# A change to a kernel

A Trainium2 kernel in Tile for eight cores. Each change is traced through the code before it is run; then its result is given, and at the end why.

## The inputs

From the reference program:

~~~python
D_MODEL = 1024
BATCH = 1
SEQ = 1024
DEPTH = 1
CHUNK = 64
D_MIX = D_MODEL
POOL_W = D_MIX // 2
POOL_WINDOWS = (2, 4, 8, 16)
N_POOL = len(POOL_WINDOWS)
POOL_GROUP = POOL_W // N_POOL
ATT_W = D_MIX - POOL_W
N_HEADS = 8
HEAD_DIM = ATT_W // N_HEADS
LEFT_CHUNKS = 8
BAND = (LEFT_CHUNKS + 1) * CHUNK
MAX_REL = 128
N_REL = 2 * MAX_REL + 1
D_FF = 2816
CONV_K = 3
PLE_DIM = 256
IN_COLS = POOL_W + 3 * ATT_W
EPS = 1e-6
kernel_name = "hybrid_pool_chunkattn_convffn_ple"
_drawn_inputs = setup_float32
def setup_float32(seed: int = 0) -> dict:
    key = jax.random.key(0)
    ks = jax.random.split(key, 20)
    f32 = jnp.float32
    nrm = lambda k, shape, s: (jax.random.normal(k, shape, f32) * s).astype(f32)
    return {
        "x": nrm(ks[0], (BATCH, SEQ, D_MODEL), 1.0),
        "p": nrm(ks[1], (DEPTH, BATCH, SEQ, PLE_DIM), 1.0),
        "norm_mix_g": 1.0 + nrm(ks[2], (DEPTH, D_MODEL), 0.02),
        "w_in": nrm(ks[3], (DEPTH, D_MODEL, IN_COLS), D_MODEL ** -0.5),
        "pool_w": nrm(ks[4], (DEPTH, N_POOL, POOL_GROUP, POOL_GROUP), POOL_GROUP ** -0.5),
        "pool_b": nrm(ks[5], (DEPTH, POOL_W), 0.01),
        "pool_scale": 1.0 + nrm(ks[6], (DEPTH, POOL_W), 0.1),
        "rel_bias": nrm(ks[7], (DEPTH, N_HEADS, N_REL), 0.5),
        "w_out": nrm(ks[8], (DEPTH, D_MIX, D_MODEL), 0.5 * D_MIX ** -0.5),
        "norm_ffn_g": 1.0 + nrm(ks[9], (DEPTH, D_MODEL), 0.02),
        "w_up": nrm(ks[10], (DEPTH, D_MODEL, 2 * D_FF), D_MODEL ** -0.5),
        "conv_w": nrm(ks[11], (DEPTH, CONV_K, D_FF), CONV_K ** -0.5),
        "conv_b": nrm(ks[12], (DEPTH, D_FF), 0.01),
        "w_down": nrm(ks[13], (DEPTH, D_FF, D_MODEL), 0.5 * D_FF ** -0.5),
        "norm_ple_g": 1.0 + nrm(ks[14], (DEPTH, D_MODEL), 0.02),
        "w_ple_gate": nrm(ks[15], (DEPTH, D_MODEL, D_MODEL), D_MODEL ** -0.5),
        "b_ple_gate": nrm(ks[16], (DEPTH, D_MODEL), 0.01),
        "w_ple": nrm(ks[17], (DEPTH, PLE_DIM, D_MODEL), 0.5 * PLE_DIM ** -0.5),
        "final_g": 1.0 + nrm(ks[18], (D_MODEL,), 0.02),
    }
def setup_float32(seed=0):
    import zlib
    import numpy as np
    out = dict(_drawn_inputs(seed))
    spreads = {}
    factors = {'norm_mix_g': 8.0,
     'pool_b': 42.288,
     'rel_bias': 3.711,
     'norm_ffn_g': 6.795,
     'conv_b': 39.396,
     'norm_ple_g': 64.0,
     'b_ple_gate': 64.0,
     'final_g': 8.423,
     'p': 2.801,
     'w_ple_gate': 4.211,
     'w_ple': 2.81}
    for name, (base, spread) in spreads.items():
        noise = np.random.default_rng([zlib.crc32(name.encode()), seed]).standard_normal(out[name].shape)
        drawn = base * np.exp(spread * noise) if base else spread * noise
        out[name] = __import__('jax').numpy.asarray(drawn.astype(out[name].dtype))
    for name, factor in factors.items():
        out[name] = (out[name] * factor).astype(out[name].dtype)
    return out
def setup_inputs():
    return {k: jnp.asarray(v).astype(jnp.bfloat16) for k, v in setup_float32(0).items()}
~~~

## The kernel

This version passes the check below.

~~~python
import numpy as np
import ml_dtypes
import concourse.bass as bass
import concourse.tile as tile
from concourse import mybir
from concourse.replica_groups import get_cc_xor_peer_info
BF = mybir.dt.bfloat16
FP = mybir.dt.float16
F32 = mybir.dt.float32
I32 = mybir.dt.int32
ACT = mybir.ActivationFunctionType
ALU = mybir.AluOpType
AX = mybir.AxisListType
EPS = 1e-6
SYNC = mybir.DependencyInfo(mybir.DependencyClass.Sync, mybir.DependencyReason.DATA)
NEG = -1e30
WINDOWS = (2, 4, 8, 16)
def input_shard_spec():
    c8 = ("core_a", "core_b", "hbm")
    return {
        "rel_bias": (None, c8, None),
        "conv_w": (None, None, c8),
        "conv_b": (None, c8),
    }
def _pool_tables():
    tab = np.zeros((8, 128, 3, 128), np.float32)
    tp = np.arange(128)[:, None]
    t = np.arange(128)[None, :]
    for r in range(8):
        win = WINDOWS[r // 2]
        inside = (tp <= t) & (tp > t - win)
        eye = (tp == t).astype(np.float32)
        tab[r, :, 0] = inside / win - eye
        tab[r, :, 1] = ((tp - 128) > t - win) / win
        tab[r, :, 2] = inside / np.minimum(t + 1, win) - eye
    return tab.reshape(8, 128, 384).astype(ml_dtypes.bfloat16)
def _consts():
    c = np.zeros((128, 3, 128), np.float32)
    c[:, 0] = np.eye(128)
    c[:, 1] = np.eye(128)[::-1]
    c[:, 2] = 1.0
    return c.reshape(128, 384).astype(ml_dtypes.bfloat16)
def _aug():
    a = np.zeros((4, 1024), np.float32)
    half = (np.arange(1024) % 128) >= 64
    a[0] = 1.0
    a[1] = np.where(half, -60000.0, 0.0)
    a[2] = 1.0
    a[3] = np.where(half, 0.0, 60000.0)
    return a.astype(np.float16)
def kernel(tc, ins, outs):
    nc = tc.nc
    out = outs[0]
    tab_d = nc.inline_tensor(_pool_tables(), name="pool_tab")
    const_d = nc.inline_tensor(_consts(), name="const_tab")
    aug_d = nc.inline_tensor(_aug(), name="aug_tab")
    ext_d = nc.dram_tensor("ext_bias", [1, 512], BF)
    pid = nc.sync.partition_id()
    me = bass.ds(pid, 1)
    pid2 = nc.scalar.partition_id()
    DMA = nc.sync.dma_start
    DMA2 = nc.scalar.dma_start
    DMA3 = nc.gpsimd.dma_start
    with (
        tc.sbuf_pool(name="sb", bufs=1) as sb,
        tc.sbuf_pool(name="w2", bufs=2) as w2,
        tc.psum_pool(name="pp", bufs=1) as pp,
    ):
        n_ps = [0]
        def ps(shape, dt=F32):
            n_ps[0] += 1
            return pp.tile(shape, dt, name=f"ps{n_ps[0]}", tag="ps", bufs=4)
        def psS(shape, dt=F32):
            n_ps[0] += 1
            return pp.tile(shape, dt, name=f"psS{n_ps[0]}", tag="S", bufs=2)
        big = sb.tile([128, 8192], BF, name="big")
        bigv = big[:].rearrange("p (h k r i) -> p h k r i", h=2, r=8, k=8)
        xs = sb.tile([128, 2, 8, 64], BF, name="xs")
        rB = sb.tile([128, 2, 8, 64], F32, name="rB")
        r2B = sb.tile([128, 8, 64], F32, name="r2B")
        rs_own = sb.tile([128, 2, 64], F32, name="rs_own")
        msend = [sb.tile([128, 8, 64], BF, name=f"msend{h}") for h in range(2)]
        mrecv = [sb.tile([128, 8, 64], BF, name=f"mrecv{h}") for h in range(2)]
        hn = [sb.tile([128, 8, 64], BF, name=f"hn{h}") for h in range(2)]
        gsend = [[sb.tile([128, 8, 64], BF, name=f"gsend{h}{j}") for j in range(3)] for h in range(2)]
        grecv = [[sb.tile([128, 8, 64], BF, name=f"grecv{h}{j}") for j in range(3)] for h in range(2)]
        Wc = sb.tile([128, 8, 1024], BF, name="Wc")
        FN = (128, 128, 96)
        shared = [big[:], Wc[:], rB[:], r2B[:]] + [m[:] for m in mrecv] + [g[:] for hh in grecv for g in hh]
        with (
            tc.collective(replica_groups=[list(range(8))], shared_outs=shared, sems=26) as cc,
            tc.manual_schedule(),
        ):
            sems = list(cc.sems)
            si = 0
            def after(dma, ins):
                tc.add_manual_dep(dma.ins, ins.ins.name, SYNC, reason="load_order")
                return dma
            def send_all(dst, src, pat):
                nonlocal si
                n = cc.remote_dma_broadcast_einops(dst, src, remote_sem=sems[si], repeat=pat)
                cc.wait_inc(sems[si], n, acquire=[dst])
                si += 1
            def a2a(dst, src):
                nonlocal si
                n = cc.remote_dma_broadcast_einops(dst, src, remote_sem=sems[si], rearrange="R p S i -> S p R i")
                cc.wait_inc(sems[si], n, acquire=[dst])
                si += 1
            def rsqrt(dst, src, x, t):
                nc.vector.tensor_scalar(x, src, 1.0 / 1024, EPS, ALU.mult, ALU.add)
                nc.vector.tensor_scalar(dst.bitcast(I32), x.bitcast(I32), -0.5, float(0x5F3759DF), ALU.mult, ALU.add)
                for _ in range(2):
                    nc.vector.scalar_tensor_tensor(t, dst, -0.5, dst, ALU.mult, ALU.mult)
                    nc.vector.tensor_tensor(t, t, x, ALU.mult)
                    nc.vector.scalar_tensor_tensor(dst, t, 1.5, dst, ALU.add, ALU.mult)
            C3 = 0.375**0.5
            def rsqrt3(dst, src, x, t, between=None):
                nc.vector.tensor_scalar(x, src, 1.0 / 1024, EPS, ALU.mult, ALU.add)
                nc.vector.tensor_scalar(dst.bitcast(I32), x.bitcast(I32), -0.5, float(0x5F3759DF), ALU.mult, ALU.add)
                nc.vector.scalar_tensor_tensor(t, dst, C3, dst, ALU.mult, ALU.mult)
                nc.vector.tensor_tensor(t, t, x, ALU.mult)
                if between is not None:
                    between()
                nc.vector.scalar_tensor_tensor(t, t, -10.0 / 3.0 * C3, t, ALU.add, ALU.mult)
                return nc.vector.scalar_tensor_tensor(dst, t, 1.875, dst, ALU.add, ALU.mult)
            def bc(col, n=64):
                return col.unsqueeze(2).to_broadcast([128, col.shape[-1], n])
            warm = sb.tile([128, 2], F32, name="warm")
            nc.vector.memset(warm[:], 0.0)
            wz = w2.tile([128, 640], BF, name="wz", tag="PT")
            nc.vector.memset(wz[:], 0.0)
            nc.scalar.activation(warm[:, 0:1], warm[:, 1:2], ACT.Exp)
            QT = sb.tile([128, 1024], FP, name="QT")
            KTn = sb.tile([128, 1024], FP, name="KTn")
            KTf = sb.tile([128, 1024], FP, name="KTf", tag="ktf")
            sc = sb.tile([128, 1], BF, name="sc")
            nc.gpsimd.memset(sc[:], 1.0)
            nc.vector.memset(QT[64:128, :], 0.0)
            nc.vector.memset(KTf[64:128, :], 0.0)
            nc.vector.memset(KTn[64:128, :], 0.0)
            def warm_pe(n):
                z = ps([128, 512])
                for _ in range(n):
                    nc.tensor.matmul(z[:], lhsT=wz[:, 0:128], rhs=wz[:, 0:512], start=True, stop=True)
            cst = sb.tile([128, 384], BF, name="cst")
            DMA2(cst[:], const_d[:])
            ident, anti, ones = cst[:, 0:128], cst[:, 128:256], cst[:, 256:384]
            x_own = sb.tile([128, 1024], BF, name="x_own", tag="x_own")
            xv = ins["x"][0].rearrange("(h r t) d -> h r t d", h=2, r=8)
            DMA(x_own[0:64, :], xv[0, me].rearrange("o t d -> (o t) d"))
            DMA2(x_own[64:128, :], xv[1, bass.ds(pid2, 1)].rearrange("o t d -> (o t) d"))
            prm = sb.tile([8, 128], BF, name="prm")
            DMA2(prm[:], ins["norm_mix_g"].rearrange("o (k c) -> (o k) c", c=128))
            prmc = sb.tile([32, 128], BF, name="prmc")
            cvr = sb.tile([4, 352], BF, name="cvr")
            wqk = sb.tile([128, 8, 128], BF, name="wqk", tag="wqk")
            wvu = sb.tile([128, 8, 128], BF, name="wvu")
            wi = ins["w_in"][0].rearrange("(k p) c -> p k c", p=128)
            def load_in(dst, base, eng=DMA, p=pid):
                return eng(dst, wi[:, :, bass.ds(p * 64 + base, 64)])
            load_in(wqk[:, :, 0:64], 512)
            load_in(wqk[:, :, 64:128], 1024)
            wug = sb.tile([128, 8, 128], BF, name="wug")
            pwo = sb.tile([128, 64], BF, name="pwo")
            DMA(wug[:], wi[:, :, bass.ds((pid // 2) * 128, 128)])
            DMA(pwo[:], ins["pool_w"][0, bass.ds(pid // 2, 1), :, bass.ds((pid % 2) * 64, 64)].rearrange("o c d -> (o c) d"))
            DMA2(ext_d[0:1, 0:128], ins["rel_bias"][0, :, 129:257])
            rb = ins["rel_bias"][0, :, 256:257]
            DMA2(ext_d[0:1, 128:256].unsqueeze(2), bass.AP(tensor=rb.tensor, offset=rb.offset, ap=[[1, 1], [0, 128], [1, 1]]))
            wqkf = sb.tile([128, 8, 128], FP, name="wqkf", tag="wqkf")
            wvuf = sb.tile([128, 8, 128], FP, name="wvuf", tag="wvuf")
            ltab = sb.tile([128, 3, 128], BF, name="ltab")
            H = sb.tile([128, 2, 128], BF, name="H")
            rsrc = ins["rel_bias"][0, :, 1:2]
            gts = sb.tile([128, 3, 1032], BF, name="gts")
            DMA3(QT[64:66, :], aug_d[0:2, :])
            DMA3(KTf[64:66, :], aug_d[2:4, :])
            DMA3(sc[64:65, 0:1], ins["rel_bias"][0, :, 256:257])
            nc.gpsimd.memset(gts[:, :, 0:8], 0.0)
            identf = sb.tile([128, 128], F32, name="identf", tag="identf")
            nc.vector.tensor_copy(identf[:], ident)
            warm_pe(8)
            xT = ps([128, 8, 128], BF)
            for k in range(8):
                nc.tensor.transpose(xT[:, k, :], x_own[:, 128 * k : 128 * k + 128], ident)
            sqx = w2.tile([128, 1024], BF, name="sqx", tag="ct")
            ss = sb.tile([128, 2], F32, name="ss")
            nc.scalar.activation(sqx[:, 0:512], x_own[:, 0:512], ACT.Square, accum_out=ss[:, 0:1])
            nc.vector.scalar_tensor_tensor(sqx[:, 512:1024], x_own[:, 512:1024], 1.0, x_own[:, 512:1024], ALU.mult, ALU.mult, accum_out=ss[:, 1:2])
            for q in range(2):
                c = slice(4 * q, 4 * q + 4)
                nc.vector.tensor_copy(xs[:, 0, c], xT[:, c, 0:64])
                send_all(bigv[:, 0, c], xs[:, 0, c], "R p k i -> S p k R i")
            hsrc = ext_d[0:1, 0:256]
            rst1 = sb.tile([128, 1], F32, name="rst1")
            rsx1 = sb.tile([128, 1], F32, name="rsx1")
            rstd1 = sb.tile([128, 1], F32, name="rstd1")
            rstt1 = sb.tile([128, 1], F32, name="rstt1")
            prmT = sb.tile([128, 64], F32, name="prmT")
            gmix = prmT[:, 0:8]
            gffn, gple, gfin = prmT[:, 16:24], prmT[:, 24:32], prmT[:, 32:40]
            tpg = ps([128, 64], BF)
            nc.tensor.transpose(tpg[:, 0:8], prm[:], ident[0:8, 0:8])
            warm_pe(4)
            nc.scalar.copy(prmT[:, 0:8], tpg[:, 0:8])
            for k in range(5):
                nc.scalar.activation(wqkf[:, k, :], wqk[:, k, :], ACT.Copy, scale=gmix[:, k : k + 1])
            nc.vector.tensor_tensor(rst1[:], ss[:, 0:1], ss[:, 1:2], ALU.add)
            rsqrt(rstd1[:], rst1[:], rsx1[:], rstt1[:])
            wuT = sb.tile([128, 8, 128], BF, name="wuT", tag="vu")
            tpu = ps([128, 8, 128], BF)
            for k in range(8):
                nc.tensor.transpose(tpu[:, k, :], wug[:, k, :], ident)
            rsb = sb.tile([128, 128], F32, name="rsb", tag="rsb")
            nc.vector.tensor_copy(rsb[:], rstd1[:].to_broadcast([128, 128]))
            prs = ps([128, 128])
            nc.tensor.transpose(prs[:], rsb[:], identf[:])
            wr = nc.vector.tensor_copy(rs_own[:].rearrange("p h i -> p (h i)"), prs[:])
            nc.vector.tensor_tensor(wqkf[:, 5:8, :], wqk[:, 5:8, :], bc(gmix[:, 5:8], 128), ALU.mult)
            nc.scalar.copy(wuT[:], tpu[:])
            after(load_in(wvu[:, :, 64:128], 1536, DMA2, pid2), wr)
            nc.scalar.copy(xs[:, 1], xT[:, :, 64:128])
            after(DMA(H[:, 0, :], bass.AP(tensor=hsrc.tensor, offset=0, ap=[[1, 128], [1, 128]])), wr)
            DMA(H[:, 1, :], bass.AP(tensor=rsrc.tensor, offset=rsrc.offset, ap=[[1, 128], [1, 128]]))
            send_all(rB[:, 0], rs_own[:, 0], "R p i -> S p R i")
            pwu = ps([128, 8, 64])
            for k in range(8):
                nc.tensor.matmul(pwu[:, k, :], lhsT=wuT[:, k, :], rhs=pwo[:], start=True, stop=True)
            nc.vector.tensor_tensor(wvuf[:, :, 0:64], pwu[:], bc(gmix), ALU.mult)
            send_all(bigv[:, 1], xs[:, 1], "R p k i -> S p k R i")
            send_all(rB[:, 1], rs_own[:, 1], "R p i -> S p R i")
            nc.gpsimd.memset(H[0:64, 1, 0:64], NEG)
            nc.gpsimd.tensor_tensor(wvuf[:, :, 64:128], wvu[:, :, 64:128], bc(gmix), ALU.mult)
            after(DMA(ltab[:].rearrange("p a b -> p (a b)"), tab_d[me].rearrange("o p f -> (o p) f")), wr)
            psb = sb.tile([128, 2], BF, name="psb")
            colS = sb.tile([128, 1], F32, name="colS")
            colB = sb.tile([128, 1], F32, name="colB")
            for i, n in enumerate(["pool_scale", "pool_b"]):
                DMA(psb[0:64, i : i + 1], ins[n][:, bass.ds(pid * 64, 64)].rearrange("o (c u) -> (o c) u", u=1))
            after(DMA(Wc[0:64], ins["w_out"][0, 0:512].rearrange("(r p) d -> p r d", p=64)), wr)
            after(DMA(Wc[64:128], ins["w_out"][0, 512:1024].rearrange("(r p) d -> p r d", p=64)), wr)
            nc.gpsimd.memset(colS[64:128], 1.0)
            nc.gpsimd.memset(colB[64:128], 0.0)
            nc.vector.tensor_scalar(QT[64:66, :], QT[64:66, :], sc[64:66, 0:1], None, ALU.mult)
            vu = sb.tile([128, 8, 128], BF, name="vu", tag="vu")
            rcol = sb.tile([128, 8], F32, name="rcol")
            def qk_mm(h, ks=range(8), pq=None):
                if pq is None:
                    pq = ps([128, 512])
                for k in ks:
                    nc.tensor.matmul(pq[:], lhsT=wqkf[:, k, :], rhs=bigv[:, h, k], start=(k == 0), stop=(k == 7))
                return pq
            def qk_out(h, pq):
                cols = slice(512 * h, 512 * h + 512)
                rv = rB[:, h].rearrange("p r i -> p (r i)")
                for e in range(2):
                    c = slice(512 * h + 256 * e, 512 * h + 256 * e + 256)
                    i = slice(256 * e, 256 * e + 256)
                    nc.vector.scalar_tensor_tensor(QT[0:64, c], pq[0:64, i], 0.125, rv[0:64, i], ALU.mult, ALU.mult)
                    nc.vector.tensor_tensor(KTn[0:64, c], pq[64:128, i], rv[64:128, i], ALU.mult)
                nc.gpsimd.tensor_copy(KTf[0:64, cols], KTn[0:64, cols])
            def vu_mm(h, ts=range(4), pvu=None):
                if pvu is None:
                    pvu = ps([128, 4, 128])
                for t in ts:
                    for k in range(8):
                        nc.tensor.matmul(pvu[:, t, :], lhsT=bigv[:, h, k, 2 * t : 2 * t + 2, :].rearrange("p r i -> p (r i)"), rhs=wvuf[:, k, :], start=(k == 0), stop=(k == 7))
                return pvu
            def row_cols(h):
                pr = ps([128, 4])
                for b in range(4):
                    nc.tensor.matmul(pr[:, b : b + 1], lhsT=rB[0:1, h, 2 * b : 2 * b + 2, :].rearrange("p r i -> p (r i)"), rhs=identf[0:1, 0:1], start=True, stop=True)
                return pr
            def row_out(h, pr):
                nc.vector.tensor_copy(rcol[:, 4 * h : 4 * h + 4], pr[:])
            def vu_out(h, pvu):
                nc.vector.tensor_tensor(vu[:, 4 * h : 4 * h + 4, :], pvu[:], bc(rcol[:, 4 * h : 4 * h + 4], 128), ALU.mult)
            st = [dict() for _ in range(8)]
            def scores(t):
                b0 = max(0, 4 - t)
                q = slice(128 * t, 128 * t + 128)
                S = psS([128, 1024])
                st[t].update(S=S, b0=b0, n=640 - 128 * b0)
                for b in range(b0, 5):
                    kb = t - 4 + b
                    ks = slice(128 * kb, 128 * kb + 128)
                    o = S[:, 128 * b : 128 * b + 128]
                    if b == 0:
                        nc.tensor.matmul(o, lhsT=QT[:, q], rhs=KTf[:, ks], start=True, stop=True)
                    elif b < 3:
                        nc.tensor.matmul(o, lhsT=QT[0:65, q], rhs=KTf[0:65, ks], start=True, stop=True)
                    else:
                        nc.tensor.matmul(o, lhsT=QT[:, q], rhs=KTn[:, ks], start=True, stop=False)
                        nc.tensor.matmul(o, lhsT=H[:, b - 3, :], rhs=anti, start=False, stop=True)
            def soft_exp(t):
                d = st[t]
                Sv = d["S"][:, 128 * d["b0"] : 640]
                nm = w2.tile([128, 1], F32, name="nm", tag="nm", bufs=3)
                nc.vector.tensor_reduce(nm[:], Sv, AX.X, ALU.max, negate=True)
                d["P"] = w2.tile([128, 640], BF, name="P", tag="P", bufs=3)
                d["sm"] = w2.tile([128, 1], F32, name="sm", tag="sm", bufs=3)
                nc.scalar.activation(d["P"][:, : d["n"]], Sv, ACT.Exp, bias=nm[:, 0:1], accum_out=d["sm"][:, 0:1])
            def soft_norm(t):
                d = st[t]
                rs = w2.tile([128, 1], F32, name="rs", tag="rs")
                nc.vector.reciprocal(rs[:], d["sm"][:])
                nc.vector.tensor_scalar(d["P"][:, : d["n"]], d["P"][:, : d["n"]], rs[:, 0:1], None, ALU.mult)
            def flip(t):
                d = st[t]
                n = d["n"]
                pt = ps([128, 640], BF)
                PT = w2.tile([128, 640], BF, name="PT", tag="PT")
                d["PT"] = PT
                for b in range(n // 128):
                    nc.tensor.transpose(pt[:, 128 * b : 128 * b + 128], d["P"][:, 128 * b : 128 * b + 128], ident)
                d["cp"] = (pt, PT, n)
            def flip_copy(t):
                pt, PT, n = st[t]["cp"]
                if t in (0, 2, 3, 4, 7):
                    nc.scalar.copy(PT[:, :n], pt[:, :n])
                else:
                    nc.vector.tensor_copy(PT[:, :n], pt[:, :n])
            def values(t):
                d = st[t]
                nb = d["n"] // 128
                po = ps([128, 128])
                d["po"] = po
                nc.tensor.matmul(po[0:64, :], lhsT=vu[:, t, 0:64], rhs=ltab[:, 2 if t == 0 else 0, :], start=True, stop=(t == 0))
                if t > 0:
                    nc.tensor.matmul(po[0:64, :], lhsT=vu[:, t - 1, 0:64], rhs=ltab[:, 1, :], start=False, stop=True)
                for b in range(nb):
                    nc.tensor.matmul(po[64:128, :], lhsT=vu[:, t - nb + 1 + b, 64:128], rhs=d["PT"][:, 128 * b : 128 * b + 128], start=(b == 0), stop=(b == nb - 1))
            def values_out(t):
                h, tt = divmod(t, 4)
                return nc.scalar.activation(msend[h][:, 2 * tt : 2 * tt + 2, :].rearrange("p s i -> p (s i)"), st[t]["po"][:], ACT.Identity, bias=colB[:, 0:1], scale=colS[:, 0:1])
            mx = [dict(), dict()]
            def mix_mm(h, i):
                pm = ps([128, 4, 64])
                mx[h]["pm", i] = pm
                for o in range(4):
                    oc = 128 * (4 * i + o)
                    for r in range(8):
                        nc.tensor.matmul(pm[:, o, :], lhsT=Wc[:, r, oc : oc + 128], rhs=mrecv[h][:, r, :], start=(r == 0), stop=(r == 7))
            def mix_res(h, i):
                c = slice(4 * i, 4 * i + 4)
                if i == 0:
                    mx[h]["hr"] = sb.tile([128, 8, 64], F32, name=f"hr{h}")
                    mx[h]["sq"] = w2.tile([128, 8, 64], BF, name="sq", tag="sq")
                    if h == 1:
                        mx[h]["hg"] = w2.tile([128, 8, 64], F32, name="hg", tag="th", bufs=1)
                hr, sq = mx[h]["hr"], mx[h]["sq"]
                nc.vector.tensor_tensor(hr[:, c], mx[h]["pm", i][:], xs[:, h, c], ALU.add)
                if h == 0:
                    nc.vector.tensor_tensor(hn[0][:, c], hr[:, c], bc(gffn[:, c]), ALU.mult)
                    send_all(bigv[:, 0, c], hn[0][:, c], "R p k i -> S p k R i")
                else:
                    nc.gpsimd.tensor_tensor(mx[h]["hg"][:, c], hr[:, c], bc(gffn[:, c]), ALU.mult)
                nc.scalar.activation(sq[:, c], hr[:, c], ACT.Square)
            def mix_sum(h):
                pn = ps([128, 64])
                mx[h]["pn"] = pn
                for k in range(8):
                    nc.tensor.matmul(pn[:], lhsT=ones, rhs=mx[h]["sq"][:, k, :], start=(k == 0), stop=(k == 7))
            def mix_norm(h, between=None):
                x = w2.tile([128, 64], F32, name="rsx", tag="rsx")
                t = w2.tile([128, 64], F32, name="rst", tag="rst")
                rstd = w2.tile([128, 64], F32, name="rstd", tag="rstd")
                r2 = rsqrt3(rstd[:], mx[h]["pn"][:], x[:], t[:], between)
                if h == 0:
                    send_all(r2B[:], rstd[:], "R p i -> S p R i")
                    load_wd(0, r2)
                    load_wd(1, r2)
                    return
                w = nc.vector.tensor_tensor(hn[h][:], mx[h]["hg"][:], rstd[:].unsqueeze(1).to_broadcast([128, 8, 64]), ALU.mult)
                send_all(bigv[:, h], hn[h][:], "R p k i -> S p k R i")
                return w
            wple = sb.tile([128, 2, 1024], BF, name="wple")
            p_own = sb.tile([128, 256], BF, name="p_own", tag="p_own")
            pT = sb.tile([128, 2, 128], BF, name="pT", tag="pT")
            pl = sb.tile([128, 2, 8, 64], F32, name="pl")
            def ple_t():
                tp = ps([128, 2, 128], BF)
                for k in range(2):
                    nc.tensor.transpose(tp[:, k, :], p_own[:, 128 * k : 128 * k + 128], ident)
                nc.vector.tensor_copy(pT[:], tp[:])
            plps = []
            def ple_mm(h):
                if h == 0:
                    plps.append(psS([128, 2, 8, 64]))
                for o in range(8):
                    for k in range(2):
                        nc.tensor.matmul(plps[0][:, h, o, :], lhsT=wple[:, k, 128 * o : 128 * o + 128], rhs=pT[:, k, 64 * h : 64 * h + 64], start=(k == 0), stop=(k == 1))
            def ple_out():
                for h in range(2):
                    nc.scalar.mul(pl[:, h], plps[0][:, h], 0.5)
            wg = sb.tile([128, 8, 352], BF, name="wg")
            wv = sb.tile([128, 8, 352], BF, name="wv")
            wu = ins["w_up"][0].rearrange("(k p) f -> p k f", p=128)
            wd = sb.tile([128, 8, 3, 1024], BF, name="wd")
            wds = ins["w_down"][0].rearrange("(r f) d -> f r d", r=8)
            wpg = [None, None]
            pv = ins["p"][0, 0].rearrange("(h r t) d -> h r t d", h=2, r=8)
            def load_ple():
                for h in range(2):
                    DMA(p_own[64 * h : 64 * h + 64, :], pv[h, me].rearrange("o t d -> (o t) d"))
                for b in range(4):
                    DMA(rcol[:, 4 + b : 5 + b], rB[0:1, 1, 2 * b : 2 * b + 2, :].rearrange("p r i -> p (r i)").unsqueeze(2))
                DMA(wple[:], ins["w_ple"][0].rearrange("(k p) d -> p k d", p=128))
            def load_up(w):
                after(DMA(wg[:], wu[:, :, bass.ds(pid * 352, 352)]), w)
                after(DMA(wv[:], wu[:, :, bass.ds(pid * 352 + 2816, 352)]), w)
            def load_wd(i, ins_):
                j, rr = divmod(i, 2)
                after(DMA(wd[0 : FN[j], 4 * rr : 4 * rr + 4, j, :], wds[128 * j : 128 * j + FN[j], 4 * rr : 4 * rr + 4, :]), ins_)
            def load_gate(i, ins_):
                wpg[i] = sb.tile([128, 4, 1024], BF, name=f"wpg{i}", tag=f"w8{i}")
                after(DMA(wpg[i][:], ins["w_ple_gate"][0, 512 * i : 512 * i + 512].rearrange("(k p) d -> p k d", p=128)), ins_)
            load_ple()
            q0 = qk_mm(0)
            r0 = row_cols(0)
            qk_out(0, q0)
            nc.gpsimd.tensor_copy(colS[0:64], psb[0:64, 0:1])
            nc.gpsimd.tensor_tensor(colB[0:64], psb[0:64, 0:1], psb[0:64, 1:2], ALU.mult)
            for i, n in enumerate(["norm_ffn_g", "norm_ple_g"]):
                DMA3(prmc[8 * i : 8 * i + 8, :], ins[n].rearrange("o (k c) -> (o k) c", c=128))
            DMA3(prmc[16:24, :], ins["final_g"].rearrange("(k c) -> k c", c=128))
            DMA3(cvr[0:3, :], ins["conv_w"][0])
            DMA3(cvr[3:4, :], ins["conv_b"][:])
            tpr = ps([128, 64], BF)
            cvT = sb.tile([128, 3, 4], F32, name="cvT")
            tpc = ps([128, 3, 4], BF)
            dg = sb.tile([128, 8, 128], BF, name="dg", tag="wqk")
            def params():
                nc.tensor.transpose(tpr[:, 0:24], prmc[0:24, :], ident[0:24, 0:24])
                nc.vector.tensor_copy(prmT[:, 16:40], tpr[:, 0:24])
                for j in range(3):
                    nc.tensor.transpose(tpc[0 : FN[j], j, :], cvr[0:4, 128 * j : 128 * j + FN[j]], ident[0:4, 0:4])
                nc.vector.tensor_copy(cvT[:, 0:2], tpc[:, 0:2])
                nc.vector.tensor_copy(cvT[0:96, 2], tpc[0:96, 2])
            scores(0)
            scores(1)
            soft_exp(0)
            soft_exp(1)
            row_out(0, r0)
            v0 = vu_mm(0, (0, 1))
            soft_norm(0)
            vu_mm(0, (2, 3), v0)
            scores(2)
            scores(3)
            flip(0)
            soft_norm(1)
            flip(1)
            soft_exp(2)
            flip_copy(0)
            vu_out(0, v0)
            flip_copy(1)
            soft_exp(3)
            q1 = qk_mm(1)
            soft_norm(2)
            soft_norm(3)
            values(0)
            values_out(0)
            flip(2)
            flip_copy(2)
            values(1)
            values_out(1)
            flip(3)
            flip_copy(3)
            qk_out(1, q1)
            v1 = vu_mm(1, (0, 1))
            values(2)
            values_out(2)
            scores(4)
            scores(5)
            soft_exp(4)
            vu_mm(1, (2, 3), v1)
            values(3)
            load_up(values_out(3))
            a2a(mrecv[0][:], msend[0][:])
            soft_exp(5)
            soft_norm(4)
            vu_out(1, v1)
            flip(4)
            scores(6)
            flip_copy(4)
            soft_norm(5)
            soft_exp(6)
            params()
            ple_t()
            mix_mm(0, 0)
            flip(5)
            scores(7)
            flip_copy(5)
            mix_res(0, 0)
            values(4)
            values_out(4)
            soft_exp(7)
            soft_norm(6)
            mix_mm(0, 1)
            mix_res(0, 1)
            ple_mm(0)
            flip(6)
            flip_copy(6)
            soft_norm(7)
            values(5)
            values_out(5)
            ple_mm(1)
            flip(7)
            flip_copy(7)
            values(6)
            values_out(6)
            mix_sum(0)
            values(7)
            values_out(7)
            a2a(mrecv[1][:], msend[1][:])
            mix_norm(0)
            nc.scalar.activation(warm[:, 0:1], warm[:, 1:2], ACT.Gelu)
            ple_out()
            upd = {}
            def up_mm(h, j, es=range(2)):
                f = FN[j]
                if (h, j) not in upd:
                    upd[h, j] = psS([128, 2, 512])
                for e in es:
                    for k in range(8):
                        nc.tensor.matmul(upd[h, j][0:f, e, :], lhsT=(wg, wv)[e][:, k, 128 * j : 128 * j + f], rhs=bigv[:, h, k], start=(k == 0), stop=(k == 7))
            def up_gate(h, j):
                f = FN[j]
                pu = upd[h, j]
                o = 8 + 512 * h
                ct = w2.tile([128, 512], F32, name="ct", tag="ct")
                val = pu[0:f, 1, :]
                if h == 0:
                    rv = r2B[0:f].rearrange("p r i -> p (r i)")
                    ev = nc.vector.tensor_tensor(gts[0:f, j, o : o + 512], pu[0:f, 0, :], rv, ALU.mult)
                    vs = w2.tile([128, 512], F32, name="vs", tag="vs")
                    val = vs[0:f]
                    nc.vector.tensor_tensor(val, pu[0:f, 1, :], rv, ALU.mult)
                    nc.scalar.activation(ct[0:f], gts[0:f, j, o : o + 512], ACT.Identity, bias=cvT[0:f, j, 3:4], scale=cvT[0:f, j, 2:3])
                else:
                    ev = nc.scalar.copy(gts[0:f, j, o : o + 512], pu[0:f, 0, :])
                    nc.scalar.activation(ct[0:f], pu[0:f, 0, :], ACT.Identity, bias=cvT[0:f, j, 3:4], scale=cvT[0:f, j, 2:3])
                    if j == 0:
                        val = w2.tile([128, 512], F32, name="vs", tag="vs")[0:f]
                        nc.vector.tensor_copy(val, pu[0:f, 1, :])
                return ev, ct, val
            def up_conv(h, j, ct, val):
                f = FN[j]
                o = 8 + 512 * h
                nc.vector.scalar_tensor_tensor(ct[0:f], gts[0:f, j, o - 1 : o + 511], cvT[0:f, j, 1:2], ct[0:f], ALU.mult, ALU.add)
                nc.vector.scalar_tensor_tensor(ct[0:f], gts[0:f, j, o - 2 : o + 510], cvT[0:f, j, 0:1], ct[0:f], ALU.mult, ALU.add)
                ge = w2.tile([128, 512], F32, name="ge", tag="ge")
                nc.scalar.activation(ge[0:f], ct[0:f], ACT.Gelu)
                return ge
            def up_send(h, j, ge, val):
                f = FN[j]
                nc.vector.tensor_tensor(gsend[h][j][0:f].rearrange("p s i -> p (s i)"), ge[0:f], val, ALU.mult)
                a2a(grecv[h][j][0:f], gsend[h][j][0:f])
            bgz = None
            for h in range(2):
                for j in range(3):
                    if (h, j) != (0, 1):
                        up_mm(h, j)
                    if (h, j) == (0, 0):
                        mix_mm(1, 0)
                        mix_mm(1, 1)
                    ev, ct, val = up_gate(h, j)
                    if (h, j) == (0, 0):
                        mix_res(1, 0)
                        mix_res(1, 1)
                    ge = up_conv(h, j, ct, val)
                    if (h, j) != (0, 0):
                        up_send(h, j, ge, val)
                    i = 3 * h + j
                    if i == 0:
                        load_wd(2, ev)
                        bgz = sb.tile([128, 1024], BF, name="bgz", tag="ktf")
                        nc.gpsimd.memset(bgz[:], 0.0)
                        up_mm(0, 1, (0,))
                        mix_sum(1)
                        hn1 = mix_norm(1)
                        up_send(0, 0, ge, val)
                        up_mm(0, 1, (1,))
                        nc.gpsimd.tensor_tensor(dg[:], ident.unsqueeze(1).to_broadcast([128, 8, 128]), bc(gfin, 128), ALU.mult)
                        load_wd(3, hn1)
                        DMA(bgz[0:1, :], ins["b_ple_gate"][:])
                    elif 1 < i < 4:
                        load_wd(i + 2, ev)
                    elif i >= 4:
                        load_gate(i - 4, ev)
            dn = [dict(), dict()]
            mhalf = sb.tile([128, 1], F32, name="mhalf")
            nc.gpsimd.memset(mhalf[:], -0.5)
            otok = sb.tile([128, 1024], BF, name="otok", tag="x_own")
            def down_mm(h, j, os):
                if "pd" not in dn[h]:
                    if h == 0:
                        pd = ps([128, 8, 64])
                        dn[h]["pd"] = [pd[:, 0:4, :], pd[:, 4:8, :]]
                    else:
                        dn[h]["pd"] = [psS([128, 4, 64])[:] for _ in range(2)]
                pd = dn[h]["pd"]
                f = FN[j]
                for o in os:
                    for r in range(8):
                        nc.tensor.matmul(
                            pd[o // 4][:, o % 4, :],
                            lhsT=wd[0:f, r, j, 128 * o : 128 * o + 128],
                            rhs=grecv[h][j][0:f, r, :],
                            start=(j == 0 and o % (8 - 4 * h) == 0 and r == 0),
                            stop=(j == 2 and o % (8 - 4 * h) == 7 - 4 * h and r == 7),
                            skip_group_check=True,
                        )
            HALF = (slice(0, 4), slice(4, 8))
            def down_out(h):
                h2 = sb.tile([128, 8, 64], F32, name=f"h2{h}", tag=("wqkf", "wvuf")[h])
                sq = w2.tile([128, 8, 64], BF, name="sq", tag="sq")
                hp = w2.tile([128, 8, 64], BF, name="hp", tag="hp")
                dn[h].update(h2=h2, sq=sq, hp=hp)
                for i, c in enumerate(HALF):
                    nc.vector.tensor_tensor(h2[:, c], dn[h]["pd"][i], mx[h]["hr"][:, c], ALU.add)
                    nc.scalar.activation(sq[:, c], h2[:, c], ACT.Square)
                    if i == 0:
                        nc.vector.tensor_tensor(hp[:, c], h2[:, c], bc(gple[:, c]), ALU.mult)
                nc.vector.tensor_tensor(hp[:, c], h2[:, c], bc(gple[:, c]), ALU.mult)
            def down_norm(h):
                pn = ps([128, 64])
                for k in range(8):
                    if h == 0 and k == 4:
                        down_mm(1, 0, range(4, 8))
                    nc.tensor.matmul(pn[:], lhsT=ones, rhs=dn[h]["sq"][:, k, :], start=(k == 0), stop=(k == 7))
                x = w2.tile([128, 64], F32, name="rsx", tag="rsx")
                t = w2.tile([128, 64], F32, name="rst", tag="rst")
                rstd = w2.tile([128, 64], F32, name="rstd", tag="rstd")
                rsqrt3(rstd[:], pn[:], x[:], t[:])
                sd = w2.tile([128, 64], BF, name="sd", tag="sd")
                nc.vector.tensor_tensor(sd[:], x[:], rstd[:], ALU.mult)
                dn[h].update(rstd=rstd, sd=sd)
            def gate_mm(h, kh, oh):
                if "pg" not in dn[h]:
                    dn[h]["pg"] = [ps([128, 4, 64]) for _ in range(2)]
                pg = dn[h]["pg"][oh]
                for o in range(4):
                    for k in range(4):
                        oc = 128 * (4 * oh + o)
                        nc.tensor.matmul(pg[:, o, :], lhsT=wpg[kh][:, k, oc : oc + 128], rhs=dn[h]["hp"][:, 4 * kh + k, :], start=(kh == 0 and o == 0 and k == 0), stop=False, skip_group_check=True)
            def gate_bias(h, oh):
                for o in range(4):
                    oc = 128 * (4 * oh + o)
                    nc.tensor.matmul(dn[h]["pg"][oh][:, o, :], lhsT=bgz[:, oc : oc + 128], rhs=dn[h]["sd"][:], start=False, stop=(o == 3), skip_group_check=True)
            def gate_elem(h):
                d = dn[h]
                z = w2.tile([128, 8, 64], F32, name="th", tag="th", bufs=1)
                hb = w2.tile([128, 8, 64], BF, name="hb", tag="hb")
                sq = w2.tile([128, 8, 64], BF, name="sq", tag="sq")
                d.update(hb=hb, sqf=sq)
                for oh, c in enumerate(HALF):
                    nc.vector.tensor_tensor(z[:, c], d["pg"][oh][:], d["rstd"][:].unsqueeze(1).to_broadcast([128, 4, 64]), ALU.mult)
                    nc.scalar.activation(z[:, c], z[:, c], ACT.Tanh, scale=0.5)
                for oh, c in enumerate(HALF):
                    nc.vector.scalar_tensor_tensor(z[:, c], z[:, c], 1.0, pl[:, h, c], ALU.add, ALU.mult)
                    nc.vector.tensor_tensor(hb[:, c], d["h2"][:, c], z[:, c], ALU.add)
                    nc.scalar.activation(sq[:, c], hb[:, c], ACT.Square)
            def gate_fin(h, pieces):
                d = dn[h]
                sl = slice(64 * h, 64 * h + 64)
                pn = ps([128, 1])
                po = [ps([128, 512]) for _ in range(2)]
                for q in range(2):
                    for k in range(4 * q, 4 * q + 4):
                        nc.tensor.matmul(po[k // 4][sl, 128 * (k % 4) : 128 * (k % 4) + 128], lhsT=d["hb"][:, k, :], rhs=dg[:, k, :], start=True, stop=True)
                    for k in range(4 * q, 4 * q + 4):
                        nc.tensor.matmul(pn[sl, :], lhsT=d["sqf"][:, k, :], rhs=ones[:, 0:1], start=(k == 0), stop=(k == 7))
                rf = sb.tile([128, 1], F32, name=f"rf{h}")
                xv_ = sb.tile([128, 1], F32, name=f"xv{h}")
                nc.vector.tensor_scalar(xv_[sl], pn[sl, :], 1.0 / 1024, EPS, ALU.mult, ALU.add)
                nc.gpsimd.tensor_tensor(rf[sl], xv_[sl], mhalf[sl], ALU.pow)
                fin = Wc[:]
                ov = out[0].rearrange("(h r t) d -> h t r d", h=2, r=8)
                w = 1024 // pieces
                cols = [slice(w * c, w * c + w) for c in range(pieces)]
                if h == 0:
                    for q in range(2):
                        nc.scalar.activation(otok[sl, 512 * q : 512 * q + 512], po[q][sl, :], ACT.Copy, scale=rf[sl, 0:1])
                    for cs in cols:
                        send_all(fin[sl, :, cs], otok[sl, cs], "R p d -> S p R d")
                else:
                    for q in range(2):
                        nc.scalar.activation(fin[sl, 0, cols[2 * q]], po[q][sl, 0:256], ACT.Copy, scale=rf[sl, 0:1])
                        nc.vector.tensor_scalar(fin[sl, 0, cols[2 * q + 1]], po[q][sl, 256:512], rf[sl, 0:1], None, ALU.mult)
                    to_root(fin, sl, cols)
                for cs in cols:
                    DMA(ov[h][:, :, cs], fin[sl, :, cs])
            def to_root(fin, sl, cols):
                ss_ = sems[si : si + len(cols)]
                for arm in tc.SwitchCoreId([mybir.EngineType.Pool], n=512):
                    r = arm.logical % 8
                    root = arm.logical - r
                    if r:
                        peer = get_cc_xor_peer_info(arm.logical, r, node_id_4=arm.node_id_4)
                        for s_, cs in zip(ss_, cols):
                            cc.remote_dma(
                                fin[sl, r, cs],
                                fin[sl, 0, cs],
                                remote_sem=s_,
                                pid=peer.peer_pid,
                                routing_id=peer.peer_routing_id,
                                dma_engine_mask=peer.peer_dma_mask,
                            )
                    else:
                        total = sum(get_cc_xor_peer_info(root + q, q, node_id_4=arm.node_id_4).peer_dma_mask.bit_count() for q in range(1, 8))
                        for s_, cs in zip(ss_, cols):
                            cc.wait_inc(s_, total, acquire=[fin[sl, 1:8, cs]])
            O8 = range(8)
            for j in range(3):
                down_mm(0, j, O8)
            down_out(0)
            down_mm(1, 0, range(4))
            down_norm(0)
            for kh in range(2):
                for oh in range(2):
                    gate_mm(0, kh, oh)
            gate_bias(0, 0)
            gate_bias(0, 1)
            gate_elem(0)
            down_mm(1, 1, O8)
            gate_fin(0, 1)
            down_mm(1, 2, O8)
            down_out(1)
            gate_mm(1, 0, 0)
            down_norm(1)
            gate_mm(1, 0, 1)
            gate_mm(1, 1, 0)
            gate_mm(1, 1, 1)
            gate_bias(1, 0)
            gate_bias(1, 1)
            gate_elem(1)
            gate_fin(1, 4)
~~~

## The check

Each version is built for the chip and then run in the instruction-level simulator with its race detector on. The run must end, and the outputs must be finite and agree with the reference within bounds. A version can fail by a data race, a semaphore race, a deadlock, NaN or inf, wrong values, a read of memory that it has not written, or a refusal by the build. The simulator fills memory that was never written with NaN and refuses most reads of bytes that still belong to an earlier tile. Tile gives a tile its slot at its first write; tiles of one tag take their slots in the order in which the code first writes them, while other ready work may be reordered; a deadlock over slots is found when the kernel is built.

## Change 1, to the kernel above

~~~diff
--- before.py
+++ after.py
@@ -162,7 +162,7 @@
             load_in(wqk[:, :, 64:128], 1024)
             wug = sb.tile([128, 8, 128], BF, name="wug")
             pwo = sb.tile([128, 64], BF, name="pwo")
-            DMA(wug[:], wi[:, :, bass.ds((pid // 2) * 128, 128)])
+            DMA(wug[:, 0:4], wi[:, 0:4, bass.ds((pid // 2) * 128, 128)])
             DMA(pwo[:], ins["pool_w"][0, bass.ds(pid // 2, 1), :, bass.ds((pid % 2) * 64, 64)].rearrange("o c d -> (o c) d"))
             DMA2(ext_d[0:1, 0:128], ins["rel_bias"][0, :, 129:257])
             rb = ins["rel_bias"][0, :, 256:257]
@@ -189,8 +189,9 @@
             nc.vector.scalar_tensor_tensor(sqx[:, 512:1024], x_own[:, 512:1024], 1.0, x_own[:, 512:1024], ALU.mult, ALU.mult, accum_out=ss[:, 1:2])
             for q in range(2):
                 c = slice(4 * q, 4 * q + 4)
-                nc.vector.tensor_copy(xs[:, 0, c], xT[:, c, 0:64])
+                wx = nc.vector.tensor_copy(xs[:, 0, c], xT[:, c, 0:64])
                 send_all(bigv[:, 0, c], xs[:, 0, c], "R p k i -> S p k R i")
+            after(DMA(wug[:, 4:8], wi[:, 4:8, bass.ds((pid // 2) * 128, 128)]), wx)
             hsrc = ext_d[0:1, 0:256]
             rst1 = sb.tile([128, 1], F32, name="rst1")
             rsx1 = sb.tile([128, 1], F32, name="rsx1")
@@ -208,25 +209,28 @@
             nc.vector.tensor_tensor(rst1[:], ss[:, 0:1], ss[:, 1:2], ALU.add)
             rsqrt(rstd1[:], rst1[:], rsx1[:], rstt1[:])
             wuT = sb.tile([128, 8, 128], BF, name="wuT", tag="vu")
-            tpu = ps([128, 8, 128], BF)
-            for k in range(8):
-                nc.tensor.transpose(tpu[:, k, :], wug[:, k, :], ident)
+            def fold_u(q):
+                c = slice(4 * q, 4 * q + 4)
+                tpu = ps([128, 4, 128], BF)
+                for k in range(4):
+                    nc.tensor.transpose(tpu[:, k, :], wug[:, 4 * q + k, :], ident)
+                nc.scalar.copy(wuT[:, c], tpu[:])
+                pwu = ps([128, 4, 64])
+                for k in range(4):
+                    nc.tensor.matmul(pwu[:, k, :], lhsT=wuT[:, 4 * q + k, :], rhs=pwo[:], start=True, stop=True)
+                nc.vector.tensor_tensor(wvuf[:, c, 0:64], pwu[:], bc(gmix[:, c]), ALU.mult)
             rsb = sb.tile([128, 128], F32, name="rsb", tag="rsb")
             nc.vector.tensor_copy(rsb[:], rstd1[:].to_broadcast([128, 128]))
             prs = ps([128, 128])
             nc.tensor.transpose(prs[:], rsb[:], identf[:])
             wr = nc.vector.tensor_copy(rs_own[:].rearrange("p h i -> p (h i)"), prs[:])
             nc.vector.tensor_tensor(wqkf[:, 5:8, :], wqk[:, 5:8, :], bc(gmix[:, 5:8], 128), ALU.mult)
-            nc.scalar.copy(wuT[:], tpu[:])
+            fold_u(0)
             after(load_in(wvu[:, :, 64:128], 1536, DMA2, pid2), wr)
             nc.scalar.copy(xs[:, 1], xT[:, :, 64:128])
             after(DMA(H[:, 0, :], bass.AP(tensor=hsrc.tensor, offset=0, ap=[[1, 128], [1, 128]])), wr)
             DMA(H[:, 1, :], bass.AP(tensor=rsrc.tensor, offset=rsrc.offset, ap=[[1, 128], [1, 128]]))
             send_all(rB[:, 0], rs_own[:, 0], "R p i -> S p R i")
-            pwu = ps([128, 8, 64])
-            for k in range(8):
-                nc.tensor.matmul(pwu[:, k, :], lhsT=wuT[:, k, :], rhs=pwo[:], start=True, stop=True)
-            nc.vector.tensor_tensor(wvuf[:, :, 0:64], pwu[:], bc(gmix), ALU.mult)
             send_all(bigv[:, 1], xs[:, 1], "R p k i -> S p k R i")
             send_all(rB[:, 1], rs_own[:, 1], "R p i -> S p R i")
             nc.gpsimd.memset(H[0:64, 1, 0:64], NEG)
@@ -419,6 +423,7 @@
             q0 = qk_mm(0)
             r0 = row_cols(0)
             qk_out(0, q0)
+            fold_u(1)
             nc.gpsimd.tensor_copy(colS[0:64], psb[0:64, 0:1])
             nc.gpsimd.tensor_tensor(colB[0:64], psb[0:64, 0:1], psb[0:64, 1:2], ALU.mult)
             for i, n in enumerate(["norm_ffn_g", "norm_ple_g"]):
@@ -591,7 +596,6 @@
             dn = [dict(), dict()]
             mhalf = sb.tile([128, 1], F32, name="mhalf")
             nc.gpsimd.memset(mhalf[:], -0.5)
-            otok = sb.tile([128, 1024], BF, name="otok", tag="x_own")
             def down_mm(h, j, os):
                 if "pd" not in dn[h]:
                     if h == 0:
@@ -617,12 +621,19 @@
                 sq = w2.tile([128, 8, 64], BF, name="sq", tag="sq")
                 hp = w2.tile([128, 8, 64], BF, name="hp", tag="hp")
                 dn[h].update(h2=h2, sq=sq, hp=hp)
-                for i, c in enumerate(HALF):
-                    nc.vector.tensor_tensor(h2[:, c], dn[h]["pd"][i], mx[h]["hr"][:, c], ALU.add)
+                parts = (HALF[0], slice(4, 6), slice(6, 8)) if h == 1 else HALF
+                for c in parts:
+                    i = c.start // 4
+                    nc.vector.tensor_tensor(h2[:, c], dn[h]["pd"][i][:, c.start - 4 * i : c.stop - 4 * i], mx[h]["hr"][:, c], ALU.add)
                     nc.scalar.activation(sq[:, c], h2[:, c], ACT.Square)
-                    if i == 0:
+                    if c.start == 0:
                         nc.vector.tensor_tensor(hp[:, c], h2[:, c], bc(gple[:, c]), ALU.mult)
+                c = HALF[1]
                 nc.vector.tensor_tensor(hp[:, c], h2[:, c], bc(gple[:, c]), ALU.mult)
+                if h == 1:
+                    h2p = w2.tile([128, 2, 64], F32, name="h2p", tag="h2p", bufs=1)
+                    dn[h]["h2p"] = h2p
+                    nc.gpsimd.tensor_tensor(h2p[:], h2[:, 6:8], pl[:, h, 6:8], ALU.add)
             def down_norm(h):
                 pn = ps([128, 64])
                 for k in range(8):
@@ -657,20 +668,29 @@
                 for oh, c in enumerate(HALF):
                     nc.vector.tensor_tensor(z[:, c], d["pg"][oh][:], d["rstd"][:].unsqueeze(1).to_broadcast([128, 4, 64]), ALU.mult)
                     nc.scalar.activation(z[:, c], z[:, c], ACT.Tanh, scale=0.5)
-                for oh, c in enumerate(HALF):
+                if h == 1:
+                    nc.gpsimd.tensor_tensor(z[:, 6:8], z[:, 6:8], pl[:, h, 6:8], ALU.mult)
+                    nc.gpsimd.tensor_tensor(hb[:, 6:8], z[:, 6:8], d["h2p"][:], ALU.add)
+                for c in (HALF[0], slice(4, 6)) if h == 1 else HALF:
                     nc.vector.scalar_tensor_tensor(z[:, c], z[:, c], 1.0, pl[:, h, c], ALU.add, ALU.mult)
                     nc.vector.tensor_tensor(hb[:, c], d["h2"][:, c], z[:, c], ALU.add)
+                for c in HALF:
                     nc.scalar.activation(sq[:, c], hb[:, c], ACT.Square)
-            def gate_fin(h, pieces):
+            def gate_fin_mm(h):
                 d = dn[h]
                 sl = slice(64 * h, 64 * h + 64)
                 pn = ps([128, 1])
-                po = [ps([128, 512]) for _ in range(2)]
+                pot = psS([128, 2, 512])
+                po = [pot[:, q] for q in range(2)]
+                d.update(pn=pn, po=po)
                 for q in range(2):
                     for k in range(4 * q, 4 * q + 4):
                         nc.tensor.matmul(po[k // 4][sl, 128 * (k % 4) : 128 * (k % 4) + 128], lhsT=d["hb"][:, k, :], rhs=dg[:, k, :], start=True, stop=True)
                     for k in range(4 * q, 4 * q + 4):
                         nc.tensor.matmul(pn[sl, :], lhsT=d["sqf"][:, k, :], rhs=ones[:, 0:1], start=(k == 0), stop=(k == 7))
+            def gate_fin(h, pieces):
+                sl = slice(64 * h, 64 * h + 64)
+                pn, po = dn[h]["pn"], dn[h]["po"]
                 rf = sb.tile([128, 1], F32, name=f"rf{h}")
                 xv_ = sb.tile([128, 1], F32, name=f"xv{h}")
                 nc.vector.tensor_scalar(xv_[sl], pn[sl, :], 1.0 / 1024, EPS, ALU.mult, ALU.add)
@@ -681,18 +701,20 @@
                 cols = [slice(w * c, w * c + w) for c in range(pieces)]
                 if h == 0:
                     for q in range(2):
-                        nc.scalar.activation(otok[sl, 512 * q : 512 * q + 512], po[q][sl, :], ACT.Copy, scale=rf[sl, 0:1])
-                    for cs in cols:
-                        send_all(fin[sl, :, cs], otok[sl, cs], "R p d -> S p R d")
+                        nc.scalar.activation(fin[sl, 0, 512 * q : 512 * q + 512], po[q][sl, :], ACT.Copy, scale=rf[sl, 0:1])
                 else:
-                    for q in range(2):
-                        nc.scalar.activation(fin[sl, 0, cols[2 * q]], po[q][sl, 0:256], ACT.Copy, scale=rf[sl, 0:1])
-                        nc.vector.tensor_scalar(fin[sl, 0, cols[2 * q + 1]], po[q][sl, 256:512], rf[sl, 0:1], None, ALU.mult)
-                    to_root(fin, sl, cols)
-                for cs in cols:
-                    DMA(ov[h][:, :, cs], fin[sl, :, cs])
+                    for e in range(2):
+                        cs = slice(256 * e, 256 * e + 256)
+                        nc.scalar.activation(fin[sl, 0, cols[e]], po[0][sl, cs], ACT.Copy, scale=rf[sl, 0:1])
+                        nc.vector.tensor_scalar(fin[sl, 0, cols[2 + e]], po[1][sl, cs], rf[sl, 0:1], None, ALU.mult)
+                    cols = [cols[i] for i in (0, 2, 1, 3)]
+                to_root(fin, sl, cols)
+                for i, cs in enumerate(cols):
+                    (DMA, DMA2)[i % 2 == 0 and h == 1](ov[h][:, :, cs], fin[sl, :, cs])
             def to_root(fin, sl, cols):
+                nonlocal si
                 ss_ = sems[si : si + len(cols)]
+                si += len(cols)
                 for arm in tc.SwitchCoreId([mybir.EngineType.Pool], n=512):
                     r = arm.logical % 8
                     root = arm.logical - r
@@ -724,15 +746,17 @@
             gate_bias(0, 1)
             gate_elem(0)
             down_mm(1, 1, O8)
-            gate_fin(0, 1)
             down_mm(1, 2, O8)
             down_out(1)
+            gate_fin_mm(0)
             gate_mm(1, 0, 0)
             down_norm(1)
+            gate_fin(0, 1)
             gate_mm(1, 0, 1)
             gate_mm(1, 1, 0)
             gate_mm(1, 1, 1)
             gate_bias(1, 0)
             gate_bias(1, 1)
             gate_elem(1)
+            gate_fin_mm(1)
             gate_fin(1, 4)
~~~

### Trace

1. Hunks in order.
- `wug` load is split: k 0:4 early, k 4:8 after `wx` on the sync queue.
- `fold_u(q)` replaces the whole-width `tpu`/`pwu` fold. It uses tag "ps", `wuT` (tag "vu") and `wvuf[:, c, 0:64]`, and runs once after `prs` and once after `qk_out(0, q0)`.
- `otok` goes.
- `down_out(1)` splits its second half and adds `h2p` (w2, one slot, 512 B).
- `gate_elem(1)` gives columns 6:8 to GpSimd.
- `gate_fin` is split; its output PSUM becomes one `psS` tile of two banks.
- Half 0 now uses `to_root`, which advances `si`. Half 1 reorders its pieces and uses two DMA queues.
- The calls at the tail move.

2. Are all bytes of `wug` written before they are read? `fold_u(0)` reads k = 0..3, `fold_u(1)` reads 4 + k = 4..7. The two DMAs write 0:4 and 4:8 with the same column slice. The second waits on the last copy to `xs[:, 0, 4:8]`, which depends only on `x_own` and `cst`. Later sync DMAs queue behind it, but none feeds that copy. No cycle.

3. Fold values: `c = slice(4q, 4q+4)`. `tpu` is [128,4,128] bf16, 1 KiB; `pwu` is [128,4,64] fp32, 1 KiB; each fits its one-bank slot. The matmul takes `wuT[:, 4*q + k]`, and the product is scaled by `gmix[:, c]`. Every matmul is a single start/stop group on its own columns, so clearing bits over the bank loses no partial sum. Trips q=0 and q=1 fill all eight k of `wvuf[..., 0:64]`; the first reader, `vu_mm(0, (0, 1))`, is written after both.

4. Can `vu` overwrite `wuT`, given that `vu = sb.tile(... tag="vu")` comes before `fold_u(1)`? The slot is taken at the first write, `vu_out(0, v0)`. The last `wuT` reader is the PE matmul of `fold_u(1)`, which precedes that and which `v0` itself needs through `wvuf`. The order is consistent, without a slot cycle.

5. Early "ps" slots: z, xT, tpg, z, then prs, tpu, pwu. Only xT stays live, until `nc.scalar.copy(xs[:, 1], ...)`, behind the `wuT` copy on ScalarE. That copy waits on transposes of loaded data, not on xT's release. At `fold_u(1)`: q0, r0, tpu, pwu are four tiles. `v0` then takes a slot freed by `qk_out`; r0 is freed by `row_out(0, r0)`, which needs no new slot. `tpr` and `tpc` take slots only in `params()`. Closed.

6. `down_out(1)`: c = 0:4 gives i=0, local 0:4; 4:6 gives i=1, local 0:2; 6:8 gives i=1, local 2:4. All columns of h2 and sq are written. After the loop `c = HALF[1]` restores the hp range 4:8; half 0 behaves as before. `h2p` reads h2[6:8] and `pl`, both SBUF fp32, legal for GpSimd; `ple_out` wrote `pl` long before.

7. `gate_elem(1)`: columns 6:8 become tanh·pl + (h2 + pl), equal to (tanh + 1)·pl + h2. VectorE covers 0:4 and 4:6, so `hb` is complete before the squares over 4:8. The second GpSimd op reads z written by the first: the Trainium skill's GPSIMD page warns only where a different core's partitions are read, and here each core keeps its own partitions. Tile also records the edge.

8. SBUF space is tight, so it is summed per partition.
- First block through Wc: 59904.
- Q/K, constants, x and parameters: 70080 cumulative.
- wqk, wvu, wug, pwo, wqkf, wvuf: 80448.
- ltab, H, gts, identf: 88432.
- prmT, vu, rsb, hr pair: 95344.
- wple, p_own, pT, pl: 104560.
- wg, wv, wd, wpg pair: 181360.
- w2: PT 2560, ct 4096, P 3840, sq 2048, th 2048, the norm triple 1536, vs 4096, ge 4096, hp 2048, sd 256, hb 2048 = 28672.
- Small tiles at 32-byte rounding: about 850.

That is about 210880; with h2p 211392. The SBUF page's usable space is about 208 KiB, or about 212,800. About 1,400 bytes remain; `otok` shared x_own's slot and frees nothing.

9. Rotating tags in the tail. "sq": `down_out(0)`, `gate_elem(0)`, `down_out(1)`, `gate_elem(1)` over two slots. `down_out(1)` reuses the one `down_norm(0)` finished. `gate_elem(0)`'s is held until `gate_fin_mm(0)`, which precedes `gate_elem(1)`. "hb" has two tiles in two slots.

10. PSUM in the tail. Tag S: pd1a, pd1b, pot0, pot1. pot0 needs pd1a, whose reader is the first add in `down_out(1)`, written before `gate_fin_mm(0)`. pot1 takes pd1b, also drained there. Tag ps: pnf0, pg1[0], pn of `down_norm(1)`, pg1[1] are four; pnf1 is a fifth, and pnf0 is freed by `gate_fin(0)` first. The earlier pd0, pn0 and pg0 pair are drained by `gate_elem(0)`. No cycle.

11. Bank conflict in the last evacuation? `pot` is [128,2,512] fp32: q=0 and q=1 are separate 2 KiB banks. ScalarE reads only `po[0]`, VectorE only `po[1]`, so the engines never share a bank. Destinations: po[0] halves go to cols[0], cols[1]; po[1] halves to cols[2], cols[3]. These are the true columns 0..1023.

12. Semaphores: before the tail, 5 input sends, 2 a2a for mrecv, 2 + 1 for half 0, 1 for half 1 and 6 up sends make 17. Half 0 takes index 17, half 1 18..21, under 26. `si += len(cols)` with `nonlocal` keeps them apart. The permutation (0,2,1,3) is the same on every core, so semaphore and piece agree.

13. May a peer write the root's Wc[0:64, r] while the root still reads Wc? A peer reaches `gate_fin(0)` only after `grecv[0]` from the root. The root's VectorE makes those gsend values after `mix_res(1, ...)`, which consumed `mix_mm(1, 0)` and `(1, 1)`, the last Wc reads. The cross-core chain closes. Half 1 uses partitions 64:128, disjoint.

14. Do non-root cores output unwritten bytes? They read Wc[0:64, 1:8], filled by the `w_out` load: finite but not the result there. Half 1 of the printed kernel already collects only at the root.

15. Could the root's Pool hang in the earlier switch? It waits for peers' half-0 sends, which precede the peers' own half-1 Pool work and need only sends already issued by the root. `h2p` is before the switch on Pool. Later Pool work merely waits. How the builder treats a second `SwitchCoreId` in mid-kernel is not in the printed lines.

16. Forecast: no fault was found. The riskiest new access is the half-0 remote write to the root's Wc; the `grecv[0]` dependency on the root's `mix_res(1, ...)` closes it. Remaining doubt lies in the two switches and the narrow SBUF margin.

Verdict before the run: it passes the check (chance of passing: 82 in 100).

### Result

The version passed the check.

## Why change 1 passed

A near version deadlocked:

~~~text
concourse.bass_interp.DeadlockException: Deadlock detected!
Tile ps66_1636 (needed by I-1637, InstMatmult from kernel.py::642) is waiting for a slot of tag 'ps' of pool 'pp' (bufs=4); all of that tag's slots are held by ps61_1599, ps62_1600, ps63_1601, ps64_1618.
If the tiles on a line above must be live at the same time, raise bufs= for their tag or give some of them another tag.
Core 0, ins I-1638, InstMatmult from kernel.py::642 deadlocked waiting for instruction I-1637, InstMatmult from kernel.py::642 to start in instruction I-1638
Core 0, ins I-1639, InstMatmult from kernel.py::642 deadlocked waiting for instruction I-1638, InstMatmult from kernel.py::642 to start in instruction I-1639
[cut]
~~~

From that version to this one:

~~~diff
--- before.py
+++ after.py
@@ -681,5 +681,6 @@
                 sl = slice(64 * h, 64 * h + 64)
                 pn = ps([128, 1])
-                po = [ps([128, 512]) for _ in range(2)]
+                pot = psS([128, 2, 512])
+                po = [pot[:, q] for q in range(2)]
                 d.update(pn=pn, po=po)
                 for q in range(2):
~~~

The passing version holds because the moved calls still fit four "ps" slots, and `pot = psS([128, 2, 512])` does that. In code order, `gate_fin_mm(0)` comes before `down_norm(1)`, and `gate_fin(0, 1)`, which drains its results, comes after. The near version's `po = [ps([128, 512]) for _ in range(2)]` therefore kept three "ps" tiles (`pn` and two `po`) live across `down_norm(1)`, and `gate_mm(1, 0, 0)` took the fourth.

The message says `ps66_1636` finds every slot held by ps61 to ps64. Counting the `n_ps` numbers through the code, ps66 is the `pn` of `down_norm(1)`, ps61 to ps63 are the `gate_fin_mm(0)` tiles and ps64 is the first `pg`. The tiles ps61 to ps63 are released only by `gate_fin(0, 1)`, whose VectorE read of `pn` is written behind the `rsqrt3` that needs ps66; its ScalarE reads of `po` need the `rf` made from that read. The tile ps64 is released only by `gate_elem(1)`, which needs the `rstd` of that same `rsqrt3`. That closes the cycle; the slot line of it is in the message, and the VectorE part is read from the code, since the message is cut.

With `po` in tag "S", the count is `pn`, `pg[0]`, `down_norm` `pn`, `pg[1]`: four. Tag "S" has room because `down_out(1)`, written before, drains the two `pd` tiles. The rule comes from the message and from `bufs=4`: tiles live at once may not exceed the slots.

On a chip. No chip run of this version is shown, and a pass in the simulator leaves that open.

The trace in hindsight. The forecast was right, and step 10 decided it: it counted four live "ps" tiles and saw `pnf0` freed before the fifth.

Step 15 is false in "It waits for peers' half-0 sends" and "Later Pool work merely waits". `cc.wait_inc` executes nothing by default and holds no engine, inside a switch arm too; here the output DMAs, which read the `acquire=` buffers `fin[sl, 1:8, cs]`, wait. The doubted Pool wait therefore does not exist. That step also rested on unseen builder behaviour.

The recounts agree: 211392 of about 212,800 bytes, 17 semaphores before the tail, then index 17 and 18 to 21. The pass settles both open doubts, the two `SwitchCoreId` uses and the narrow space margin.

To carry over. When a producer is split from its drain and other work is moved between them, count the tiles of each tag live across the gap in first-write order, and check that no slot's release is queued behind the work that needs that slot.
